# A change to a kernel

A Trainium2 kernel in Tile. Each change is traced through the code before it is run; then its result is given, and at the end why.

## The inputs

From the reference program:

~~~python
D_MODEL = 1024
BATCH = 1
SEQ = 1024
DEPTH = 1
DEC_BATCH = 1
DEC_SEQ = 32
PAST_LEN = 512
CHUNK = 64
N_HEADS = 16
HEAD_DIM = 64
ATTN_WIDTH = N_HEADS * HEAD_DIM
CONV_WIDTH = D_MODEL
CONV_K = 31
CONV_HIST = CONV_K - 1
Q_BLOCK = 128
EPS = 1e-6
OFF_Q = 0
OFF_K = OFF_Q + ATTN_WIDTH
OFF_V = OFF_K + ATTN_WIDTH
OFF_F = OFF_V + ATTN_WIDTH
OFF_GA = OFF_F + N_HEADS
OFF_UA = OFF_GA + ATTN_WIDTH
OFF_UB = OFF_UA + CONV_WIDTH
OFF_GB = OFF_UB + CONV_WIDTH
OFF_MA = OFF_GB + CONV_WIDTH
OFF_MB = OFF_MA + D_MODEL
IN_WIDTH = OFF_MB + D_MODEL
kernel_name = "fox_conformer_gated_hybrid_step"
_drawn_inputs = setup_inputs
def setup_inputs(seed: int = 0) -> dict:
    key = jax.random.key(seed)
    ks = jax.random.split(key, 20)
    nrm = lambda k, shape, scale: jax.random.normal(k, shape, jnp.float32) * scale
    return {
        "x_prompt": nrm(ks[0], (BATCH, SEQ, D_MODEL), 1.0),
        "x_sample": nrm(ks[1], (DEC_BATCH, DEC_SEQ, D_MODEL), 1.0),
        "cache_k": nrm(ks[2], (DEPTH, DEC_BATCH, PAST_LEN, N_HEADS, HEAD_DIM), 1.0),
        "cache_v": nrm(ks[3], (DEPTH, DEC_BATCH, PAST_LEN, N_HEADS, HEAD_DIM), 1.0),
        "cache_logf": jax.nn.log_sigmoid(nrm(ks[4], (DEPTH, DEC_BATCH, PAST_LEN, N_HEADS), 1.0) + 2.5),
        "state_conv": nrm(ks[5], (DEPTH, DEC_BATCH, CONV_HIST, CONV_WIDTH), 0.5),
        "norm_g": 1.0 + nrm(ks[6], (DEPTH, D_MODEL), 0.02),
        "w_in": nrm(ks[7], (DEPTH, D_MODEL, IN_WIDTH), D_MODEL ** -0.5),
        "b_f": jax.random.uniform(ks[8], (DEPTH, N_HEADS), jnp.float32, 1.0, 4.0),
        "q_g": 1.0 + nrm(ks[9], (DEPTH, HEAD_DIM), 0.02),
        "k_g": 1.0 + nrm(ks[10], (DEPTH, HEAD_DIM), 0.02),
        "w_dw": nrm(ks[11], (DEPTH, CONV_K, CONV_WIDTH), CONV_K ** -0.5),
        "b_dw": nrm(ks[12], (DEPTH, CONV_WIDTH), 0.02),
        "ln_g": 1.0 + nrm(ks[13], (DEPTH, CONV_WIDTH), 0.02),
        "ln_b": nrm(ks[14], (DEPTH, CONV_WIDTH), 0.02),
        "w_pa": nrm(ks[15], (DEPTH, ATTN_WIDTH, D_MODEL), ATTN_WIDTH ** -0.5),
        "w_pb": nrm(ks[16], (DEPTH, CONV_WIDTH, D_MODEL), CONV_WIDTH ** -0.5),
        "w_out": nrm(ks[17], (DEPTH, D_MODEL, D_MODEL), D_MODEL ** -0.5),
    }
def setup_inputs(seed=0):
    import zlib
    import numpy as np
    out = dict(_drawn_inputs(seed))
    spreads = {}
    factors = {'cache_logf': 6.42, 'q_g': 8.0, 'b_dw': 7.667, 'ln_g': 8.0, 'ln_b': 8.0}
    for name, (base, spread) in spreads.items():
        noise = np.random.default_rng([zlib.crc32(name.encode()), seed]).standard_normal(out[name].shape)
        drawn = base * np.exp(spread * noise) if base else spread * noise
        out[name] = __import__('jax').numpy.asarray(drawn.astype(out[name].dtype))
    for name, factor in factors.items():
        out[name] = (out[name] * factor).astype(out[name].dtype)
    return out
~~~

## The kernel

This version passes the check below. Parts that the changes do not touch are left out, as marked.

~~~python
from contextlib import ExitStack
import numpy as np
import concourse.bass as bass
import concourse.tile as tile
from concourse import mybir
F32 = mybir.dt.float32
F32R = mybir.dt.float32r
BF16 = mybir.dt.bfloat16
AF = mybir.ActivationFunctionType
ALU = mybir.AluOpType
AX = mybir.AxisListType
D = 1024
T = 1024
TS = 32
TT = T + TS
PAST = 512
H = 16
HD = 64
KT = 8
CH = 352
KC = 31
EPS = 1e-6
UW = 30 + T + 30 + TS
CW = T + 30 + TS
LNO = ((), (0,), (1, 2), (3,), (4, 5), (6,), (7,))
LNEXP, EXPTANH = "natural_log_exp_and_others", "exp_and_others"
R_U, R_V, R_QK, R_S, R_A = 0.25, 0.17, 0.19, 0.24, 0.165
HT = TT // 2
HC = HT // 2
SPAIRS = [(g, 2 * i) for g in ("gb", "mb") for i in range(4)]
FILLS = [("u", 4), ("ga", 1), ("ga", 2), ("ga", 3), ("u", 5), ("ga", 4), ("ga", 5), ("ga", 6), ("u", 6), ("ga", 7),
         ("ma", 0), ("ma", 1), ("u", 7), ("ma", 2), ("ma", 3), ("ma", 4), ("ma", 5),
         ("ma", 6), ("ma", 7)]
NWARM = 46
SAT = (2, 6, 10, 14)
SKEYS = PAST + TS
VC = 260
GROUPS = ("ua", "ub", "ga", "ma", "k", "q", "gb", "mb")
OUTW = ("pb", "pa", "out")
WIDX = {(g, f): i * 8 + f for i, g in enumerate(GROUPS + OUTW) for f in range(8)}
V_NG, V_BDW, V_LNG, V_LNB, V_QG, V_KG, V_WDW, V_BF = 0, 8, 16, 24, 32, 33, 34, 282
NV = 298
C_ID, C_CM, C_SM, C_BO = 0, 128, 256, 288
NCST = 416
WSP = ((0, 3), (3, 6), (6, 8))
XCH = ((0, 256), (256, 384), (640, 416))
def build(tc, xT, xt, wv, wf, ckT, cv, clT, stT, vec, cst, yT, kT, vO, lfO, cpT, csT):
    nc = tc.nc
    es = ExitStack()
    PS = bass.MemoryType.PSUM
    def pool(name, bufs=1, stack=es, **kw):
        return stack.enter_context(tc.tile_pool(name=name, bufs=bufs, reuse_waits="tile", **kw))
    dram = es.enter_context(tc.tile_pool(name="scr", bufs=1, space=bass.MemoryType.DRAM))
    s_q = dram.tile([2, D, T], F32, name="s_q")
    s_k = dram.tile([2, D, T], F32, name="s_k")
    s_v = dram.tile([8, 128, H, 128], F32, name="s_v")
    s_vs = dram.tile([TS, D], F32, name="s_vs")
    s_aq = dram.tile([H, 4, T], F32, name="s_aq")
    s_ak = dram.tile([H, 4, T], F32, name="s_ak")
    s_cs = dram.tile([H, SKEYS], F32, name="s_cs")
    s_g = {g: dram.tile([8, 128, TT], F32, name=f"s_{g}") for g in ("ma", "mb", "ga", "gb")}
    s_ya = dram.tile([8, 128, TT], F32, name="s_ya")
    s_y = dram.tile([8, 128, TT], F32, name="s_y")
    s_o = dram.tile([8, 128, TT], F32, name="s_o")
    s_m = dram.tile([128, TT], F32, name="s_m")
    cp = pool("cp")
    wp = pool("wp", 2)
    lnp = pool("lnp")
    mean = lnp.tile([128, TT], F32, name="mean")
    rstd = lnp.tile([128, TT], F32, name="rstd")
    rawp = [wp]
    wslot = [0, 1]
    def f32(ap):
        return ap.bitcast(F32)
    def big_tile(p, tag):
        return p.tile([128, D if p is wp else TT], F32, name=tag, tag=tag, bufs=1)
    def whole(t):
        return t[:, :D].rearrange("p (k n) -> p k n", k=KT)
    def load_raw(key, offset=2000):
        with tc.high_priority(offset=offset):
            rawp.append(rawp.pop(0))
            raw = whole(big_tile(rawp[-1], "raw"))
            nc.sync.dma_start(raw, wf[WIDX[key]])
        return raw
    def split_w(raw, offset=2000):
        with tc.high_priority(offset=offset):
            slot = wslot.pop(0)
            wslot.append(slot)
            wh = wp.tile([128, KT, 128], F32R, name="wh", tag=f"wh{slot}", bufs=1)
            nc.scalar.copy(wh, raw)
            wl = wp.tile([128, KT, 128], F32R, name="wl", tag=f"wl{slot}", bufs=1)
            for k0, k1 in WSP:
                nc.gpsimd.tensor_sub(wl[:, k0:k1, :], raw[:, k0:k1, :], f32(wh[:, k0:k1, :]))
        return wh, wl
# ... lines 95 to 103 left out
    late = []
    chores = []
    pace = {"tick": 0, "n": 0, "rate": 0.0, "credit": 0.0}
    def later(n, fn):
        pace["n"] += 1
        late.append((pace["tick"] + n, pace["n"], fn))
        late.sort(key=lambda e: e[:2])
    def beat():
        pace["tick"] += 1
        while late and late[0][0] <= pace["tick"]:
            late.pop(0)[2]()
        if taps or chores:
            pace["credit"] += pace["rate"]
        while pace["credit"] >= 0 and (taps or chores):
            if chores:
                cost, fn = chores.pop(0)
                fn()
            else:
                cost = taps.pop(0)() or 1.0
            pace["credit"] -= cost
    plan = []
    split = {}
    def fetch():
        if plan:
            key = plan.pop(0)
            split[key] = split_v(key[1]) if key[0] == "v" else split_w(load_raw(key))
    def steps(key, rh, rl, pspool, evac):
        w = split.pop(key) if key in split else split_w(load_raw(key))
        for c in range(3):
            ps = pspool.tile([128, CH], F32, name="pj", tag="pj")
            for kt in range(KT):
                mms(ps, w, rh, rl, csl(c), range(kt, kt + 1), kt == 0, kt == KT - 1)
                beat()
                if (c, kt) == (0, 5) and not split:
# ... lines 138 to 147 left out
    xh = xp.tile([128, KT, TT], F32R, name="xh", tag="h")
    xl = xp.tile([128, KT, TT], F32R, name="xl", tag="l")
    X = lambda kt, sl: xh[:, kt, sl]
    XL = lambda kt, sl: xl[:, kt, sl]
    sgs = []
    def t528():
        return sgs[0].tile([128, HT], F32, name="t", tag="t", bufs=6)
    def t352():
        if len(sgs) == 2:
            return sgs[1].tile([128, CH], F32, name="t", tag="t", bufs=3)
        return t528()[:, :CH]
    pps = ExitStack()
    pq = pool("pq", 1, stack=pps, space=PS)
    pjA = pool("pjA", 4, stack=pps, space=PS)
# ... lines 162 to 167 left out
    st = pool("st", 2, stack=pps, space=PS)
    tr = pool("tr", 1, stack=pps, space=PS)
    pcv = ExitStack()
    cvp = pool("cvp", 2, stack=pcv, side="right")
    us = {}
    taps = []
    pend = []
    def pump(n):
        for _ in range(min(n, len(taps))):
            taps.pop(0)()
    PCS = ((0, T, 0), (T + 30, TS, T))
    sides = {}
    def rounded(y):
        yr = cvp.tile([128, TT], F32R, name="shift", bufs=1)
        for o, n, a in PCS:
            nc.scalar.copy(yr[:, a:a + n], y[:, o:o + n])
        return yr
    def shift_of(yr):
# ... lines 186 to 188 left out
        with tc.high_priority(offset=3000):
# ... lines 190 to 195 left out
        sides["shift"] = shift
# ... lines 197 to 199 left out
    def from_shift(f, y):
        shift = sides["shift"]
        for o, n, a in PCS:
            nc.vector.tensor_sub(y[:, o:o + n], y[:, o:o + n], shift[:, a:a + n])
    def into_sums(f, y):
# ... lines 205 to 215 left out
        if f == 7:
            sides["ready"] = True
    def sums(f):
        return [lambda: from_shift(f, sides["y", f]), lambda: into_sums(f, sides["y", f])]
    def conv_taps(f):
        u = us.pop(f)
        def tap(i):
            w = vec_t[:, V_WDW + f * KC + i:V_WDW + f * KC + i + 1]
            if i == 0:
                y = sides["y", f] = cvp.tile([128, CW], F32, name="y", tag="y")
                nc.scalar.activation(y, u[:, 0:CW], AF.Identity, bias=vcol(V_BDW, f), scale=w)
                return 0.1
            y = sides["y", f]
            t = nc.vector.scalar_tensor_tensor(y, u[:, i:i + CW], w, y, op0=ALU.mult, op1=ALU.add)
            if "attention" in sides:
# ... lines 231 to 234 left out
        taps.extend(items[:4] + pend + items[4:])
        pend[:] = sums(f) if f else []
        if f == 7:
            taps.extend(pend)
# ... lines 239 to 242 left out
    def u_tile(f):
        if f > 2:
            pump(len(taps) - 66)
# ... lines 246 to 254 left out
    def u_steps(f, pj):
        u = u_tile(f)
        def ev_ub(c, sl, ps):
            for a, b in pieces(c * CH, CH):
                nc.scalar.copy(u[:, b], ps[:, a])
            if c == 2:
                for b in (slice(30, 30 + T), slice(60 + T, 60 + T + TS)):
                    sides["sigmoid"] = nc.scalar.activation(u[:, b], u[:, b], AF.Sigmoid)
# ... lines 263 to 282 left out
    xip = pool("xip", 1, stack=xi, side="right")
# ... lines 284 to 294 left out
    with tc.high_priority(offset=9000):
# ... lines 296 to 356 left out
    def x_split(c, ws, u, jobs):
# ... lines 358 to 360 left out
        def project(kt):
            for w, ps in zip(ws, pss):
                mms(ps[:, :n], w, X, XL, sl, range(kt, kt + 1), kt == 0, kt == KT - 1)
            if kt == KT - 1:
                for a, b in pieces(o, n):
                    nc.scalar.copy(u[:, b], pss[0][:, a])
# ... lines 367 to 372 left out
        for kt in range(KT):
# ... lines 374 to 378 left out
            nc.scalar.mul(xh[:, kt, sl], pt[:, :n], vcol(V_NG, kt))
            nc.vector.scalar_tensor_tensor(xl[:, kt, sl], pt[:, :n], vcol(V_NG, kt), f32(xh[:, kt, sl]),
# ... lines 381 to 384 left out
            if len(behind) > 2:
                behind.pop(0)()
# ... lines 387 to 390 left out
    def high(i, p):
        ks = slice(*WSP[p])
        nc.scalar.copy(ws0[i][0][:, ks, :], raws[i][:, ks, :])
    def low(i, p, eng):
        ks = slice(*WSP[p])
        eng.tensor_sub(ws0[i][1][:, ks, :], raws[i][:, ks, :], f32(ws0[i][0][:, ks, :]))
    part = cp.tile([128, 1], F32, name="part")
    squares(0)
    squares(1, sl=half[0])
    squares(1, False, half[1], part)
    nc.vector.tensor_add(rs9[:, 1:2], rs9[:, 1:2], part)
# ... lines 402 to 419 left out
    plan.extend([("ub", 1), ("ua", 1), ("v", 0), ("v", 1), ("ub", 2), ("ua", 2), ("v", 2), ("v", 3), ("ub", 3), ("ua", 3)])
    for f in range(8):
        plan.extend([("k", f), ("q", f)])
    plan.extend([("ga", 0), ("ub", 4)])
# ... lines 424 to 447 left out
    rawp.extend(pool(f"rx{i}", 1, stack=prw, side="right") for i in range(2))
    u_done(0)
    pv = ExitStack()
    zp = pool("zp", 1, stack=pv)
# ... lines 452 to 454 left out
    vp = pool("vp", 2, stack=pvw, side="right")
# ... lines 456 to 459 left out
    nc.vector.tensor_add(xsm, f32(xh[:, :, T:]), f32(xl[:, :, T:]))
    def split_v(c):
        wh2, wl2, raws2 = [], [], []
        for hf in range(2):
            with tc.high_priority(offset=1500):
                raw = vm[:, hf]
                nc.sync.dma_start(raw, wv[c, :, hf * 4:hf * 4 + 4, :])
                wh, wl = vwhs[:, 2 * (c % 2) + hf], vwls[:, 2 * (c % 2) + hf]
                nc.scalar.copy(wh, raw)
                for k in (0, 2):
                    nc.gpsimd.tensor_sub(wl[:, k:k + 2, :], raw[:, k:k + 2, :], f32(wh[:, k:k + 2, :]))
            wh2.append(wh)
            wl2.append(wl)
            raws2.append(raw)
        def running():
# ... lines 475 to 479 left out
            pace["credit"] -= 1.3
            later(4, lambda: gathered(ps))
        def gathered(ps):
            v4 = vm[:TS, 2]
            for j in range(4):
                nc.scalar.copy(v4[:, j, :], ps[32 * j:32 * j + 32, :VC])
# ... lines 486 to 490 left out
        later(14, running)
        return wh2, wl2
    pace["rate"] = R_U
    u_proj(1, pj)
    for c in range(4):
        if c == 2:
            pace["rate"] = R_U
            u_proj(2, pj)
            while ("y", 0) not in sides or len(taps) > 62:
                pump(1)
            yr = rounded(sides["y", 0])
            def shifted():
                shift_of(yr)
                taps[:0] = sums(0)
            later(9, shifted)
        pace["rate"] = R_V
        wh2, wl2 = split.pop(("v", c))
        for t in range(8):
            ps = pj.tile([128, 512], F32, name="pjv", tag="pj")
            n = 0
            for kt in range(KT):
                sl = slice(t * 128, t * 128 + 128)
                wh, wl = wh2[kt // 4][:, kt % 4, :], wl2[kt // 4][:, kt % 4, :]
                for a, b in ((xh[:, kt, sl], wh), (xl[:, kt, sl], wh), (xh[:, kt, sl], wl)):
# ... lines 515 to 520 left out
            nc.scalar.copy(vf, ps[:, :256])
            vb = vp.tile([128, 4, 128], F32R, name="vb", tag="vb", bufs=5)
            nc.scalar.copy(vb[:, :, 0:64], ps[:, :256].rearrange("p (h d) -> p h d", h=4))
            nc.scalar.copy(z[:, t, 4 * c:4 * c + 4], ps[:, 256:260])
# ... lines 525 to 529 left out
            later(3, low)
# ... lines 531 to 533 left out
    fp = pool("fp", 1, stack=pv)
# ... lines 535 to 537 left out
    def log_sigmoid():
# ... lines 539 to 558 left out
        chores.extend([(0.3, op) for op in ops] + [(0.0, forget_sums)])
    def forget_sums():
# ... lines 561 to 570 left out
        for c in range(3):
            later(14 * c + 8, lambda c=c: turned(c))
    def forget_rows(lfT):
# ... lines 574 to 591 left out
        def out():
            for dst, rows in ((s_aq, (on16, on16, ch, cl)), (s_ak, (nch, ncl, on16, on16))):
                for i, rw in enumerate(rows):
# ... lines 595 to 598 left out
        chores.extend(ops + [(0.0, out)])
    pqk = ExitStack()
    tp = pool("tp", 2, stack=pqk, side="right")
    def qk(g, f):
        gv, dst, smp = (vec_t[:, V_KG:V_KG + 1], s_k, ks_t) if g == "k" else (qg8, s_q, qs_t)
        qn = tp.tile([128, TT], F32, name="qn", tag="qn")
        def ev(c, sl, ps):
# ... lines 606 to 609 left out
            nc.scalar.copy(sqh, sqf)
            def low():
                nc.vector.tensor_sub(sql, sqf, f32(sqh))
            later(2, low)
            later(11, lambda: root(c, sl, ps, sqh, sql))
        def root(c, sl, ps, sqh, sql):
# ... lines 616 to 620 left out
            sides["exp"] = nc.scalar.activation(ri, ri, AF.Exp, scale=-0.5)
            def scaled():
                nc.vector.scalar_tensor_tensor(qn[:, sl], ps, gv, ri, op0=ALU.mult, op1=ALU.mult)
                later(6, lambda: out(c))
            later(4, scaled)
        def out(c):
# ... lines 627 to 630 left out
            nc.scalar.copy(qh[:, :n], qn[:, o])
# ... lines 632 to 637 left out
                nc.gpsimd.tensor_scalar(smp[:, f, :], qn[:, T:TT], 1.0, 1.0, op0=ALU.mult, op1=ALU.mult)
        proj((g, f), X, XL, pj, ev)
    def tables_again(last="sigmoid", tables=LNEXP):
        t = nc.scalar.preload_act_table_set(tables)
        tc.add_manual_dep(t.ins, sides[last].ins.name,
                          mybir.DependencyInfo(mybir.DependencyClass.NoSync, mybir.DependencyReason.DATA),
                          reason="tables behind another's")
        sides["tables"] = t
    def gate_steps(g, f, pj):
        def ev(c, sl, ps):
            t = t352()
            nc.scalar.copy(t, ps)
            nc.sync.dma_start(s_g[g][f, :, sl], t)
        return steps((g, f), X, XL, pj, ev)
    class Head:
        def __init__(self, h):
            self.h = h
        def load(self):
            h = self.h
            self.q = [hp.tile([n, T], F32R, name=a, tag=f"{a}{h % 2}", bufs=1)
                      for a, n in (("QA", 68), ("QB", 128), ("KA", 68), ("KB", 128))]
            QA, QB, KA, KB = self.q
            hs = slice(64 * h, 64 * h + 64)
            nc.sync.dma_start(f32(QB[0:64]), s_q[1, hs, :])
            nc.sync.dma_start(f32(QB[64:128]), s_q[0, hs, :])
            nc.sync.dma_start(f32(KB[0:64]), s_k[0, hs, :])
            nc.sync.dma_start(f32(KB[64:128]), s_k[1, hs, :])
            nc.sync.dma_start(f32(QA[0:64]), s_q[0, hs, :])
            nc.sync.dma_start(f32(QA[64:68]), s_aq[h])
            nc.sync.dma_start(f32(KA[0:64]), s_k[0, hs, :])
            nc.sync.dma_start(f32(KA[64:68]), s_ak[h])
            if h == 0:
                self.load_v()
        def load_v(self):
            h = self.h
            self.V = hp.tile([128, 8, 128], F32R, name="V", tag="V", bufs=1)
            nc.sync.dma_start(f32(self.V), s_v[:, :, h, :].rearrange("b t d -> t b d"))
    pace["rate"] = R_U
    u_proj(3, pj)
    tables_again()
    pace["rate"] = R_QK
    for f in range(8):
        if f == 6:
            assert not chores
            pv.close()
            p2 = ExitStack()
            hp = pool("hp", 1, stack=p2)
            sgs.extend((None, pool("sg", 1, stack=p2)))
            heads = [Head(h) for h in range(H)]
        qk("k", f)
        if f == 7:
            heads[0].load()
        qk("q", f)
        if f == 1:
            log_sigmoid()
    for _ in gate_steps("ga", 0, pj):
        pass
    while late:
        beat()
    tables_again("exp", EXPTANH)
    order.close()
    pqk.close()
# ... lines 700 to 706 stand in the diff
    pq = pool("pq", 1, stack=ppq, space=PS)
    pe = ExitStack()
    pe.enter_context(tc.manual_schedule(engines={E.PE}))
    pace["rate"] = R_A
    psS = pool("psS", 2, stack=ppq, space=PS)
    psT = pool("psT", 3, stack=ppq, space=PS)
    ap = pool("ap", 2, stack=p2, side="right")
    class FillBanks:
        n = 0
        def tile(self, *a, **k):
            self.n += 1
            if "drain" not in sides or self.n % 2:
                return pq.tile(*a, **k)
            return psT.tile([128, 512], F32, name="pj", tag="T")[:, :CH]
    pjF = FillBanks()
    def filler():
        for g, f in FILLS:
            if g == "u":
                yield from u_steps(f, pjF)
            else:
                yield from gate_steps(g, f, pjF)
    flow = filler()
    def fill(n):
        for _ in range(n):
            next(flow, None)
    class Sample:
        def __init__(self, g):
            self.g = g
        def load(self):
            g = self.g
            self.kc = kc = ap.tile([128, 2, PAST], F32, name="kc", tag="kc", bufs=1)
            nc.sync.dma_start(kc, ckT[2 * g:2 * g + 2].rearrange("a p n -> p a n"))
            self.vc = vc = ap.tile([128, 4, 256], F32, name="vc", tag="ot")
            nc.sync.dma_start(vc, cv[:, :, 256 * g:256 * g + 256])
            self.pf = pf = ap.tile([128, SKEYS], F32, name="pf", tag="pf", bufs=1)
            for j in range(4):
                nc.sync.dma_start(pf[32 * j:32 * j + 32, :], s_cs[4 * g + j:4 * g + j + 1, :].broadcast_to([32, SKEYS]))
        def scores(self):
            g, kc, pf = self.g, self.kc, self.pf
            ps = psS.tile([128, 2, 512], F32, name="psS", tag="S")
            for j in range(4):
                rows = slice(64 * (j % 2), 64 * (j % 2) + 64)
                q = qs_t[rows, 2 * g + j // 2, :]
                nc.tensor.matmul(ps[32 * j:32 * j + 32, 0, :], q, kc[rows, j // 2, :], start=True, stop=True)
                nc.tensor.matmul(ps[32 * j:32 * j + 32, 1, :TS], q, ks_t[rows, 2 * g + j // 2, :],
                                 start=True, stop=True)
            nc.vector.scalar_tensor_tensor(pf[:, :PAST], ps[:, 0, :], cq[:, g:g + 1], pf[:, :PAST],
                                           op0=ALU.add, op1=ALU.subtract)
            nc.vector.scalar_tensor_tensor(pf[:, PAST:], ps[:, 1, :TS], cq[:, g:g + 1], pf[:, PAST:],
                                           op0=ALU.add, op1=ALU.subtract)
            nc.vector.tensor_add(pf[:, PAST:], pf[:, PAST:], smask)
            nm = ap.tile([128, 3], F32, name="nm", tag="nm", bufs=6)
            nc.vector.tensor_reduce(nm[:, 0:1], pf, axis=AX.X, op=ALU.max, negate=True)
            nc.scalar.activation(pf, pf, AF.Exp, bias=nm[:, 0:1], accum_out=nm[:, 1:2])
            nc.vector.reciprocal(nm[:, 2:3], nm[:, 1:2])
            nc.vector.tensor_scalar(pf, pf, nm[:, 2:3], None, op0=ALU.mult)
        def turn(self):
            pf = self.pf
            self.pts = pts = ap.tile([128, 7, 128], F32, name="pts", tag="kc", bufs=1)
            g = self.g
            nc.gpsimd.memset(pts[:, 4:7, :], 0.0)
# ... lines 768 to 772 left out
            nc.scalar.copy(pts[:, 0:4, :], pt.rearrange("p (b q) -> p b q", b=4))
            pt = psT.tile([128, 512], F32, name="ptr2", tag="T")
            nc.tensor.transpose(pt[:TS, :128], pf[:, PAST:], ident)
            nc.scalar.copy(pts[:TS, 4, :], pt[:TS, :128])
        def values(self):
# ... lines 778 to 785 left out
            nc.scalar.copy(self.oq, po[:, :64])
        def finish(self):
# ... lines 788 to 791 left out
            nc.scalar.copy(os_t[0:64, 2 * g:2 * g + 2, :], p4[:, :, 0, :])
            nc.vector.tensor_copy(os_t[64:128, 2 * g:2 * g + 2, :], p4[:, :, 1, :])
    class Block:
        def __init__(self, head, i):
            self.head, self.i = head, i
        def scores(self):
            i = self.i
            QA, QB, KA, KB = self.head.q
# ... lines 800 to 815 left out
            with tc.issue_after(sides["tables"].ins):
                nc.scalar.activation(P[:, :nk].rearrange("p (b w) -> p b w", b=nb), ps[:, :nb, :w], AF.Exp,
                                     bias=nm[:, 0:1], accum_out=nm[:, 1:2])
            nc.vector.reciprocal(nm[:, 2:3], nm[:, 1:2])
            nc.gpsimd.tensor_scalar(P[:, :nk], P[:, :nk], nm[:, 2:3], 1.0, op0=ALU.mult, op1=ALU.mult)
        def turn(self):
            i, P = self.i, self.P
            if i % 2 == 0:
                tg = f"{(i // 2) % 2}"
                pth, ptl = [ap.tile([128, i + 2, 256], F32R, name=a, tag=a + tg, bufs=1) for a in ("pth", "ptl")]
                nc.gpsimd.memset(f32(pth[:, i + 1, 0:128]), 0.0)
                nc.gpsimd.memset(f32(ptl[:, i + 1, 0:128]), 0.0)
                self.head.p = pth, ptl
            self.p = self.head.p
            pth, ptl = self.p
            qo = slice((i % 2) * 128, (i % 2) * 128 + 128)
            for u in range((i + 4) // 4):
                nj = min(4, i + 1 - 4 * u)
                pt = psT.tile([128, 512], F32, name="ptr2", tag="T")
                for j in range(nj):
                    nc.tensor.transpose(pt[:, 128 * j:128 * j + 128],
                                        P[:, 128 * (4 * u + j):128 * (4 * u + j) + 128], ident)
                p3 = pt[:, :128 * nj].rearrange("p (j q) -> p j q", j=nj)
                js = slice(4 * u, 4 * u + nj)
                nc.scalar.copy(pth[:, js, qo], p3)
                nc.vector.tensor_sub(ptl[:, js, qo], p3, f32(pth[:, js, qo]))
        def values(self):
            if self.i % 2 == 0:
                return
            c, e = self.i // 2, self.head.h % 2
            pth, ptl = self.p
            V, ot = self.head.V, self.head.ot
            njb = 2 * c + 2
            po = psT.tile([128, 512], F32, name="po", tag="T")
            for j in range(njb):
                nc.tensor.matmul(po[:, :256], V[:, j, :], pth[:, j, :], start=(j == 0), stop=False)
                nc.tensor.matmul(po[:, :256], V[:, j, :], ptl[:, j, :], start=False, stop=(j == njb - 1))
            osl = slice(c * 256, c * 256 + 256)
            own = slice(64 * e, 64 * e + 64)
            oth = slice(64 - 64 * e, 128 - 64 * e)
            nc.scalar.copy(ot[own, osl], po[oth, :256])
            nc.vector.tensor_add(ot[own, osl], ot[own, osl], po[own, :256])
            if e == 1 and c == 3:
                nc.sync.dma_start(s_o[self.head.h // 2, :, :T], ot)
    seq = []
    for h in heads:
        seq += [Block(h, i) for i in range(8)]
        if h.h - 1 in SAT:
            seq.insert(len(seq) - 7, Sample(SAT.index(h.h - 1)))
    def start(b):
        if getattr(b, "i", 1) == 0:
            h = b.head
            if h.h % 2 == 0:
                h.ot = heads[h.h + 1].ot = ap.tile([128, T], F32, name="ot", tag="ot", bufs=2)
        b.scores()
    def pending(b):
        return isinstance(b, Sample) or b.i % 2
    def x32(eng, kt, hf):
        t, sl = t528(), slice(hf * HT, hf * HT + HT)
        eng.tensor_add(t, f32(xh[:, kt, sl]), f32(xl[:, kt, sl]))
        return t
    xf = []
    part = {}
    def high_of(i, j, t):
# ... lines 880 to 913 stand in the diff
            self.g, self.f = SPAIRS[k]
            self.ps = {}
            x = 2 + k % 2
            self.slots = x, 5 - x, wslot[0], wslot[1]
        def load(self):
            self.r0, self.r1 = load_raw((self.g, self.f)), load_raw((self.g, self.f + 1))
        def split(self, i, src, n=2):
            pool = wp if self.slots[i] < 2 else sfp
            wh, wl = [pool.tile([128, KT, 128], F32R, name=a, tag=f"{a}{self.slots[i]}", bufs=1) for a in ("wh", "wl")]
            nc.scalar.copy(wh[:, :4 * n, :], src)
            with tc.high_priority(offset=3000):
                for k in range(0, 4 * n, 4):
                    nc.gpsimd.tensor_sub(wl[:, k:k + 4, :], src[:, k:k + 4, :], f32(wh[:, k:k + 4, :]))
            self.w[i] = wh, wl
        def made(self, i):
            if i == 0:
                self.w = [None] * 4
                self.split(0, self.r0)
            elif i == 1:
                self.sa = whole(big_tile(srp, "sa"))
                nc.vector.tensor_add(self.sa[:, 4:, :], self.r1[:, :4, :], self.r1[:, 4:, :])
                nc.vector.tensor_sub(self.sa[:, :4, :], self.sa[:, 4:, :], self.r0[:, :4, :])
                pace["credit"] -= 0.9
            elif i == 2:
                self.split(1, self.sa)
            elif i == 3:
                sb = self.sb = whole(big_tile(srp, "sb"))
                nc.vector.tensor_sub(sb[:, :4, :], self.r0[:, :4, :], self.r1[:, :4, :])
                nc.vector.tensor_sub(sb[:, 4:, :], self.r0[:, 4:, :], self.sa[:, :4, :])
                pace["credit"] -= 0.9
            elif i == 4:
                self.split(2, self.sb)
            else:
                self.split(3, self.r1[:, 4:, :], 1)
        def product(self, i):
            tag, wi, half, mov = PRODUCTS[i]
            if i < 4:
                self.ps[tag] = ps4.tile([128, 2, 512], F32, name="ps4", tag=tag)
            ps = self.ps[tag]
            wh, wl = self.w[wi]
            for c in range(2):
                for kt in range(4):
                    h, l = mov(kt, c)
                    k = 4 * half + kt
                    for n, (a, x) in enumerate(((wh, h), (wl, h), (wh, l))):
                        nc.tensor.matmul(ps[:, c, :HC], a[:, k, :], x, start=(i < 4 and kt == 0 and n == 0),
                                         stop=(kt == 3 and n == 2), skip_group_check=(i >= 4))
                    beat()
                    yield
            later(2, lambda: self.evac(i, ps[:, :, :HC]))
        def evac(self, i, ps):
            two = lambda t: t.rearrange("p (c n) -> p c n", c=2)
            if i == 0:
                self.u = pup.tile([128, HT], F32, name="pu", tag="pu")
                nc.scalar.copy(two(self.u), ps)
                return
            if i == 4:
                t = t528()
                nc.scalar.copy(two(t), ps)
                self.out(0, 0, t)
                return
            pace["credit"] -= 0.43
            if i == 1:
                nc.vector.tensor_add(two(self.u), two(self.u), ps)
            elif i == 2:
                self.v = t528()
                nc.vector.tensor_add(two(self.v), two(self.u), ps)
            elif i == 3:
                nc.vector.tensor_add(two(self.v), two(self.v), ps)
                self.out(1, 1, self.v)
            else:
                t = t528()
                nc.vector.tensor_add(two(t), two(self.u), ps)
                self.out(0, 1, t) if i == 5 else self.out(1, 0, t)
        def out(self, m, hf, t):
            nc.sync.dma_start(s_g[self.g][self.f + m, :, hf * HT:hf * HT + HT], t)
    def part_of(kt0, hf):
        o = hf * HT
        return lambda kt, c: [x[:, kt0 + kt, o + c * HC:o + c * HC + HC] for x in (xh, xl)]
    def form(i):
# ... lines 994 to 1011 stand in the diff
            i = (2, 1, 0, 3)[f // 2]
            slots[f // 2] = (ar if i < 3 else ar2).tile([128, 2, 2, TT], F32R, name="ah", tag=f"s{i}")
        return slots[f // 2][:, 0, f % 2, :], slots[f // 2][:, 1, f % 2, :]
    def big(name):
        return bg.tile([128, TT], F32, name=name, tag="big")
    halves_of = {}
    def a_load(f, a, g):
        nc.sync.dma_start(g, s_g["ga"][f])
        nc.sync.dma_start(a[:, :T], s_o[f, :, :T])
        halves_of[f] = a, g
    def a_make(f):
        a, g = halves_of.pop(f)
        nc.scalar.activation(g, g, AF.Silu)
        nc.vector.tensor_copy(a[:, T:], os_t[:, f, :])
        nc.vector.tensor_mul(a, a, g)
        h, l = slot_of(f)
        nc.scalar.copy(h, a)
        nc.vector.tensor_sub(l, a, f32(h))
    fill(8)
    start(seq[0])
    fill(4)
    start(seq[1])
    start(seq[2])
    for n, b in enumerate(seq):
        if n + 3 < len(seq):
            start(seq[n + 3])
        if n + 5 < len(seq) and getattr(seq[n + 5], "i", 1) == 0:
            seq[n + 5].head.load()
        if n + 6 < len(seq) and isinstance(seq[n + 6], Sample):
            seq[n + 6].load()
        if isinstance(b, Sample):
            fill(4)
# ... lines 1044 to 1050 stand in the diff
        if n >= 3 and isinstance(seq[n - 3], Sample):
            seq[n - 3].finish()
        if n >= 2 and getattr(seq[n - 2], "i", 0) == 7 and seq[n - 2].head.h + 1 < H:
            heads[seq[n - 2].head.h + 1].load_v()
    split["ma", 7] = split_w(load_raw(("ma", 7)))
    for b in seq[-2:]:
        if pending(b):
            b.values()
    p2.close()
    pe.close()
    order = ExitStack()
    order.enter_context(tc.manual_schedule(engines={E.PE, E.DVE, E.Activation}))
    sgs[:] = [pool("sgS")]
    ar = pool("ar", 1)
    pS = ExitStack()
    rss = [pool(f"rs{i}", 1, stack=pS) for i in range(2)]
    rawp.extend(rss)
# ... lines 1068 to 1094 stand in the diff
        elif n == 2:
            later(2, lambda: a_make(0))
            later(3, lambda: a_load(2, big_tile(srp, "sa"), big_tile(srp, "sb")))
            later(6, lambda: a_make(1))
            later(7, lambda: a_load(3, big_tile(rss[0], "raw"), big_tile(rss[1], "raw")))
        elif n == 4:
            rawp[:] = [wp]
            later(1, lambda: a_make(2))
            later(2, lambda: a_load(4, big_tile(srp, "sa"), big_tile(srp, "sb")))
            later(5, lambda: a_make(3))
            later(6, lambda: a_load(5, big_tile(rss[0], "raw"), big_tile(rss[1], "raw")))
        elif n == 5:
            raw = load_raw(("pa", 0))
            later(1, lambda: split.update({("pa", 0): split_w(raw)}))
        elif n == 6:
            later(1, lambda: a_make(4))
            later(6, lambda: a_make(5))
    pace["rate"] = R_S
    for k, p in enumerate(pairs):
# ... lines 1114 to 1128 stand in the diff
                    nxt.load()
                for m, (ai, at) in enumerate(((3, 2), (4, 1), (5, 2), (5, 4), (6, 2))):
                    if ai == i:
                        later(at, lambda m=m: nxt.made(m))
            else:
                last_pair(n, i)
            for _ in p.product(i):
                pass
    while late:
        beat()
    order.close()
    pS.close()
    pcv.close()
    rawp[:] = [wp]
    ar2 = pool("ar2", 1)
    p3 = ExitStack()
    es.enter_context(tc.manual_schedule(engines={E.PE}))
    pq = pool("pq", 1, stack=p3, space=PS)
    pj3 = pool("pj3", 7, stack=p3, space=PS)
    class Banks3:
        n = 0
        def tile(self, *a, **k):
            self.n += 1
            return (pq if self.n % 8 == 0 else pj3).tile(*a, **k)
    pjC = Banks3()
    pap = ExitStack()
    bg = pool("bg", 5, stack=pap, side="right")
    sg2 = pool("sg2", 4, stack=p3, side="right")
    rawp.extend(pool(f"rw{i}", 1, stack=p3, side="right") for i in range(2))
    def layernorm():
        shift = big("shift")
        nc.sync.dma_start(shift, s_m)
        def over_channels(acc):
            for c in range(3):
                pm = pjC.tile([128, CH], F32, name="pj", tag="pj")
                nc.tensor.matmul(pm, ones_f, acc[:, csl(c)], start=True, stop=True)
                yield csl(c), pm
        for sl, pm in over_channels(mean):
            nc.scalar.mul(mean[:, sl], pm, 1.0 / D)
        for sl, pm in over_channels(rstd):
            t = sg2.tile([128, CH], F32, name="sma", tag="sma")
            nc.scalar.activation(t, mean[:, sl], AF.Square)
            nc.vector.scalar_tensor_tensor(rstd[:, sl], pm, 1.0 / D, t, op0=ALU.mult, op1=ALU.subtract)
            nc.vector.tensor_add(mean[:, sl], mean[:, sl], shift[:, sl])
            nc.vector.tensor_scalar(rstd[:, sl], rstd[:, sl], EPS, None, op0=ALU.add)
        y, v = big("root"), big("var")
        nc.scalar.activation(y, rstd, AF.Ln)
        nc.scalar.activation(y, y, AF.Exp, scale=-0.5)
        nc.vector.tensor_copy(v, rstd)
        newton(rstd, v, y)
    chl = []
    def ln_out(f):
        y, g = big("y3"), big("g3")
        nc.sync.dma_start(y, s_y[f])
        nc.sync.dma_start(g, s_g["gb"][f])
        nc.vector.tensor_sub(y, y, mean)
        nc.vector.tensor_mul(y, y, rstd)
        nc.scalar.activation(y, y, AF.Silu, bias=vcol(V_LNB, f), scale=vcol(V_LNG, f))
        nc.scalar.activation(g, g, AF.Silu)
        nc.vector.tensor_mul(y, y, g)
        if not chl:
            chl.append(xp.tile([128, KT, TT], F32R, name="c_h", tag="h"))
            chl.append(xp.tile([128, KT, TT], F32R, name="c_l", tag="l"))
        nc.scalar.copy(chl[0][:, f, :], y)
        nc.gpsimd.tensor_sub(chl[1][:, f, :], y, f32(chl[0][:, f, :]))
    for f in (6, 7):
# ... lines 1195 to 1201 left out
    def outproj(g, rh, rl, mk, between=lambda f: None):
        w = split.pop((g, 0)) if (g, 0) in split else split_w(load_raw((g, 0)))
# ... lines 1204 to 1208 left out
        with tc.high_priority(offset=4000):
# ... lines 1210 to 1214 left out
    def mk_pa(f):
        sma = [sg2.tile([128, CH], F32, name="sma", tag="sma") for _ in range(3)]
        for c in range(3):
            nc.sync.dma_start(sma[c], s_g["ma"][f, :, csl(c)])
# ... lines 1219 to 1223 left out
    def halves():
        at = dict(slots)
        return [lambda kt, sl, h=h: at[kt // 2][:, h, kt % 2, sl] for h in (0, 1)]
    outproj("pa", *halves(), mk_pa, ln_step)
    ch_, cl_ = chl
    def mk_pb(f):
# ... lines 1230 to 1235 left out
        def ev(c, sl, ps):
            nc.vector.scalar_tensor_tensor(smb[:, sl], smb[:, sl], 1.0, ps, op0=ALU.add, op1=ALU.mult)
            nc.vector.tensor_add(smb[:, sl], smb[:, sl], ya[:, sl])
            nc.scalar.copy(h[:, sl], smb[:, sl])
# ... lines 1240 to 1257 left out
def layouts(x_prompt, x_sample, cache_k, cache_v, cache_logf, state_conv, norm_g, w_in, b_f, q_g, k_g,
# ... lines 1259 to 1265 left out
    off = {"q": 0, "k": D, "v": 2 * D, "f": 3 * D, "ga": 3 * D + H, "ua": 4 * D + H, "ub": 5 * D + H,
           "gb": 6 * D + H, "ma": 7 * D + H, "mb": 8 * D + H}
# ... lines 1268 to 1321 left out
~~~

## The check

Each version is built for the chip and then run in the instruction-level simulator with its race detector on. The run must end, and the outputs must be finite and agree with the reference within bounds. A version can fail by a data race, a semaphore race, a deadlock, NaN or inf, wrong values, a read of memory that it has not written, or a refusal by the build. The simulator fills memory that was never written with NaN and refuses most reads of bytes that still belong to an earlier tile. Tile gives a tile its slot at its first write; tiles of one tag take their slots in the order in which the code first writes them, while other ready work may be reordered; a deadlock over slots is found when the kernel is built. The race detector takes semaphore waits and drains, with what follows from them, as order. Queue order serves between TensorE's matmuls and transposes, except in the row-tile case below; on another engine it does not order a compute instruction's write after an earlier compute instruction's read, whatever the distance. It also counts as data races, when nothing orders them, two engines on one PSUM bank and 32-partition quadrant, reads included; two matmuls from different row tiles of one tiling mode into one bank and quadrant; and two Pool instructions in which different Q7 cores both read or both write the same 16 partitions, the cores being counted from each operand's start partition. A wait on an engine's compute instruction covers its earlier compute instructions. Most reads of SBUF or PSUM bytes last written under another tensor's name are refused, padding included.

## Change 1, to the kernel above

~~~diff
--- before.py
+++ after.py
@@ -700,7 +700,7 @@
     prw.close()
     pps.close()
     rawp[:] = [wp]
-    sides["attention"] = True
+    sides["attention"] = True; print("ATT", len(taps), pace["credit"])
     ones_f = cp.tile([128, 128], F32, name="ones_f", tag="ob")
     nc.gpsimd.memset(ones_f, 1.0)
     ppq = ExitStack()
@@ -880,34 +880,31 @@
         nc.scalar.copy(xf[i][:, 0, j, :], t)
     def low_of(i, j, t):
         nc.vector.tensor_sub(xf[i][:, 1, j, :], t, f32(xf[i][:, 0, j, :]))
-    def form_adds(j):
-        part[j] = x32(nc.gpsimd, j, 1), x32(nc.gpsimd, j + 4, 1)
-    def form_sums(j, fourth):
-        b12, b22 = part[j]
+    def form_sums(j):
+        b12 = x32(nc.vector, j, 1)
         b11 = x32(nc.vector, j, 0)
         nc.vector.tensor_sub(b11, b12, b11)
         high_of(1, j, b11)
+        b22 = x32(nc.vector, j + 4, 1)
+        nc.vector.tensor_sub(third[j], b22, b12)
         nc.vector.tensor_sub(b22, b22, b11)
         high_of(2, j, b22)
         part[j] = b11, b22
-        if fourth:
-            b21 = x32(nc.vector, j + 4, 0)
-            nc.vector.tensor_sub(b21, b21, b22)
-            high_of(0, j, b21)
-            part[j] = b11, b22, b21
+    def form_fourth(j):
+        b21 = x32(nc.vector, j + 4, 0)
+        nc.vector.tensor_sub(b21, b21, part[j][1])
+        high_of(0, j, b21)
+        part[j] += b21,
     def form_lows(j):
         for i, t in zip((1, 2, 0), part.pop(j)):
             low_of(i, j, t)
-    def fourth_adds(j):
-        t2 = t528()
-        nc.gpsimd.tensor_add(t2, f32(xf[2][:, 0, j, :]), f32(xf[2][:, 1, j, :]))
-        part[j] = t2, x32(nc.vector, j + 4, 0)
-    def fourth_form(j):
-        t2, b21 = part[j]
-        nc.vector.tensor_sub(b21, b21, t2)
-        high_of(0, j, b21)
-    def fourth_low(j):
-        low_of(0, j, part.pop(j)[1])
+    third = {}
+    def third_high():
+        for j in range(4):
+            nc.scalar.copy(xh[:, j, HT:], third[j])
+    def third_low():
+        for j in range(4):
+            nc.vector.tensor_sub(xl[:, j, HT:], third[j], f32(xh[:, j, HT:]))
     class Pair:
         def __init__(self, k):
             self.k = k
@@ -994,18 +991,6 @@
         return lambda kt, c: [xf[i][:, a, kt, c * HC:c * HC + HC] for a in (0, 1)]
     PRODUCTS = (("a", 0, 0, part_of(0, 0)), ("b", 1, 0, form(2)), ("c", 1, 1, form(1)), ("d", 2, 0, part_of(0, 1)),
                 ("a", 0, 1, part_of(4, 0)), ("c", 2, 1, part_of(4, 1)), ("d", 3, 0, form(0)))
-    third = {}
-    def third_sums(js, eng):
-        for j in js:
-            third[j] = x32(eng, j, 1), x32(nc.gpsimd, j + 4, 1)
-    def third_form(js):
-        for j in js:
-            t, b = third[j]
-            nc.vector.tensor_sub(t, b, t)
-            nc.scalar.copy(xh[:, j, HT:], t)
-    def third_low(js):
-        for j in js:
-            nc.vector.tensor_sub(xl[:, j, HT:], third[j][0], f32(xh[:, j, HT:]))
     slots = {}
     def slot_of(f):
         if f % 2 == 0:
@@ -1044,7 +1029,7 @@
             b.turn()
         else:
             b.turn()
-            if b.i < 7 or b.head.h % 2 == 0:
+            if b.i < 7:
                 fill(4)
         if n >= 2 and pending(seq[n - 2]):
             seq[n - 2].values()
@@ -1068,27 +1053,27 @@
     srp = pool("srp", 1, stack=pS)
     sfp = pool("sfp", 1, stack=pS)
     pup = pool("pup", 1, stack=pS)
-    sides["drain"] = True
+    sides["drain"] = True; print("DRAIN", len(taps), pace["credit"], pace["tick"])
     xf.extend(ar.tile([128, 2, 4, HT], F32R, name="xf", tag=f"s{i}") for i in range(3))
     pairs = [Pair(k) for k in range(len(SPAIRS))]
-    pace["credit"] = -9.0
-    form_adds(0)
+    pace["credit"] = -24.0
+    later(1, pairs[0].load)
     for j in range(4):
-        later(8 * j + 2, lambda j=j: form_sums(j, j < 2))
-        if j < 3:
-            later(8 * j + 4, lambda j=j: form_adds(j + 1))
-        later(8 * j + 6, lambda j=j: form_lows(j))
-    later(10, pairs[0].load)
-    for i, at in enumerate((22, 25, 27, 35, 37)):
+        if j % 2 == 0:
+            t3 = big_tile(srp, "sb") if j == 0 else big_tile(rss[1], "raw")
+        third[j] = t3[:, (j % 2) * HT:(j % 2) * HT + HT]
+        later(18 * j + 2, lambda j=j: form_sums(j))
+        later(18 * j + 7, lambda j=j: form_fourth(j))
+        later(18 * j + 12, lambda j=j: form_lows(j))
+    for i, at in enumerate((30, 46, 50)):
         later(at, lambda i=i: pairs[0].made(i))
-    later(39, lambda: third_sums((0, 1), nc.gpsimd))
     for _ in flow:
         pass
     ppq.close()
-    ps4 = pool("ps4", 1, stack=pS, space=PS)
+    print("PS4", pace["tick"], len(late));ps4 = pool("ps4", 1, stack=pS, space=PS)
     def last_pair(n, i):
         if n == 0:
-            pump(len(taps))
+            print("LEFT", len(taps), pace["credit"]); pump(len(taps))
             a_load(0, big_tile(srp, "sa"), big_tile(srp, "sb"))
         elif n == 1:
             a_load(1, big_tile(rss[0], "raw"), big_tile(rss[1], "raw"))
@@ -1114,15 +1099,11 @@
         nxt = pairs[k + 1] if k + 1 < len(pairs) else None
         later(2, lambda: p.made(5))
         if k == 0:
-            pace["credit"] -= 8.0
-            later(1, lambda: third_form((0, 1)))
-            later(3, lambda: (third_low((0, 1)), third_sums((2, 3), nc.vector)))
-            later(8, lambda: third_form((2, 3)))
-            later(10, lambda: third_low((2, 3)))
-            for j in (2, 3):
-                later(8 * j, lambda j=j: fourth_adds(j))
-                later(8 * j + 5, lambda j=j: fourth_form(j))
-                later(8 * j + 8, lambda j=j: fourth_low(j))
+            pace["credit"] -= 3.0
+            later(1, third_high)
+            later(3, third_low)
+            later(9, lambda: p.made(3))
+            later(11, lambda: p.made(4))
         for n, i in enumerate(range(7) if nxt else (0, 1, 2, 3, 5, 6, 4)):
             if nxt:
                 if i == 0:
~~~

### Trace

1. The diff in order.
- Prints are added at "ATT", "DRAIN", "PS4" and "LEFT".
- `form_adds`, `fourth_adds`, `fourth_form` and `fourth_low` go. `form_sums`, `form_fourth` and `form_lows` now cover all four j on DVE, using tag "t" (6 slots) and `xf` tags s0 to s2.
- `third` becomes halves of two big tiles, tag "sb" in `srp` and tag "raw" in `rss[1]`. `third_high` and `third_low` write `xh`/`xl[:, j, HT:]`.
- The fill condition becomes `if b.i < 7:`, so filler steps move from the attention loop into the drain.
- The drain's `later` ticks and credit change, and `pairs[0].load` moves to tick 1.
- In pair 0, `made(3)` and `made(4)` move into the pair loop.

2. Arithmetic of the forms. b11 becomes b12 - b11. `third[j]` = b22 - b12 is taken before b22 is reduced by b11, which equals the old `tensor_sub(t, b, t)`. b21 is x - b22, where the old code rebuilt b22 from `xf[2]`. `part[j] += b21,` appends to a tuple, and `zip((1, 2, 0), ...)` matches the order b11, b22, b21. The operands are SBUF fp32 on DVE, and the ACT copy writes F32R as before. This closes.

3. Space for `third`. `big_tile` outside `wp` has TT = 1056 columns and HT = 528, so the halves are 0:528 and 528:1056. Both are written by `form_sums` before `third_high` reads them. Product "d" (i = 3) reads the new right half, and `third_low` at tick 3 of pair 0 comes before it (product 3 starts after 24 ticks). This closes.

4. Tag "t". Each j takes b12, b11, b22 and b21. b12 is free after the `third` subtraction, and the other three are free after `form_lows` ten ticks later. Filler tiles are freed by their stores. Three long-lived tiles out of six leave room. This closes.

5. How many filler steps remain at the drain? `steps` makes 3 x 8 = 24 beats per weight. FILLS holds 7 ga, 8 ma and 4 u entries. A u entry is two weights (its body is partly left out), so the total is 15 x 24 + 4 x 48 = 552.
- Before: 8 + 4, plus four Samples x 4, plus 120 blocks x 4 = 508, leaving 44. The old last drain tick of 39 fits that.
- After: 112 blocks x 4 + 28 = 476, leaving 76. The new last tick, 18*3+12 = 66, also fits.

6. Where does 476 fall? Running sums are u4 48, ga1-3 120, u5 168, ga4-6 240, u6 288, ga7 312, ma0-1 360, u7 408, ma2 432, ma3 456, ma4 480. The loop now ends 20 steps into ma4. Before, 508 lay 4 steps into ma6 (504 to 528). So `split["ma", 7] = split_w(load_raw(("ma", 7)))` used to come when only ma7 remained to be loaded. It now comes with ma5 and ma6 unstarted.

7. Which slots do these splits take? `slot = wslot.pop(0)` and `wslot.append(slot)` alternate two tags, each with `bufs=1`. Call ma4's slot a.
- Before: ma6 a, ma7 b, with ma5's use of b over. Sound.
- Now, if ma5 is not already split: ma4 a, ma7 b (explicit, before `p2.close()`), ma5 a at tick 4, ma6 b at tick 28.
- ma6's `wh` therefore shares a single-slot tag with ma7's `wh`, which is first written earlier in the code and not yet read.

8. Can that wait end? ma6's `nc.scalar.copy(wh, raw)` needs ma7's `wh` released, which takes ma7's matmuls. TensorE is under `manual_schedule` (`E.PE` in both `pe` and `order`), so ma7's matmuls follow ma6's 24 steps. Those read ma6's `wh`, which cannot be written. ACT cannot skip either, being manual in `order`. That is a cycle over slots: ma6 weights -> release of ma7 weights -> ma7 matmuls -> ma6 matmuls -> ma6 weights.

9. Could a prefetch of ma5 break the pattern? In `steps`, `if (c, kt) == (0, 5) and not split:` heads a left-out body, where `fetch()` is the plausible call. If ma5 were fetched during ma4, the order would be ma4 a, ma5 b, ma7 a, ma6 b, with no cycle. `fetch` needs entries in `plan`. The printed extensions end with `plan.extend([("ga", 0), ("ub", 4)])`, where ub 4 is just the first filler weight, and `filler` adds none. In the attention phase ACT is not manual, so `load_raw` and `split_w` at priority offset 2000 can move ahead unaided, which is a reason for the plan to stop there. On the printed lines ma5 is not prefetched. Lines 424 to 447 could still extend the plan.

10. Could ma6 be prefetched in the drain instead? With ma7 in `split`, `not split` is false, so no fetch happens at (0, 5) of ma5. ma6 goes through `else split_w(load_raw(key))`. This leaves step 8 standing.

11. Remaining places, briefly.
- `rawp` rotates by two extra loads in the drain (ma5, ma6), so raw slots shift for the pairs. Reads of an older raw, such as `made(3)` after `nxt.load()`, only hold back an SP DMA, since the release waits for all accessors and none of them needs that DMA.
- Pair 0's `sb` is first written after `third_low` is traced.
- Left-over taps are run by `pump(len(taps))` in `last_pair`.
- Product 1 reads `xf[2]` and `w[1]`. `form_lows(3)` at 66 and `made(2)` at 50 both lie inside the 76 ticks.
None of these produces a race or stale data.

12. Weighing. The new arithmetic and buffers hold. The moved fills bring forward the point in the filler at which ma7 takes its weight slot, and ma6 then needs that same slot ahead of ma7's matmuls in fixed TensorE order. With the plan as printed this is certain on any schedule and is found when the kernel is built. The forecast is a deadlock over slots; the doubt is a hidden prefetch of ma5, which would turn the alternation and leave the version sound.

Verdict before the run: it deadlocks (chance of passing: 27 in 100).

### Result

The version deadlocked.

~~~text
DeadlockException: Deadlock detected!
Tile raw_11210 (needed by I-11211, InstDMACopy from kernel.py::83) is waiting for a slot of tag 'raw' (without tag= or offset=, a tile's tag is its name) of pool 'wp' (bufs=1); all of that tag's slots are held by raw_11069.
Tile raw_11444 (needed by I-11445, InstDMACopy from kernel.py::83) is waiting for a slot of tag 'raw' (without tag= or offset=, a tile's tag is its name) of pool 'rs0' (bufs=1); all of that tag's slots are held by raw_11071.
If the tiles on a line above must be live at the same time, raise bufs= for their tag or give some of them another tag.
  line 1299, in kernel: with tile.TileContext(nc, schedule_with_timeline_sim=True) as tc:
~~~

## Trying a fix

The message's first line fits ma6's raw: with `if b.i < 7:`, ma5 and ma6 both load in the drain. `later(1, pairs[0].load)` takes wp (raw_11069) and rs0 (raw_11071), ma5 then rs1, and ma6 wp again (raw_11210). raw_11069 is released only by `made(3)`, now in pair 0 on manual DVE behind products whose matmuls follow ma6's on manual PE: a cycle. raw_11444 is pair 1's `r0`, behind pair 0's `r1`, a consequence. Step 11 dismissed this wait. Step 8's cycle over the weight slot remains behind it. The repair must split in filler order and leave ma7 a raw slot: ma5 splits early, ma6's raw enters wp before the pair, and ma7 uses rs1 before `third[2]`, first written at tick 38.

~~~diff
--- before.py
+++ after.py
@@ -1038,5 +1038,6 @@
         if n >= 2 and getattr(seq[n - 2], "i", 0) == 7 and seq[n - 2].head.h + 1 < H:
             heads[seq[n - 2].head.h + 1].load_v()
-    split["ma", 7] = split_w(load_raw(("ma", 7)))
+    split["ma", 5] = split_w(load_raw(("ma", 5)))
+    raw6 = load_raw(("ma", 6))
     for b in seq[-2:]:
         if pending(b):
@@ -1058,5 +1059,7 @@
     pairs = [Pair(k) for k in range(len(SPAIRS))]
     pace["credit"] = -24.0
-    later(1, pairs[0].load)
+    later(6, lambda: split.update({("ma", 6): split_w(raw6)}))
+    later(7, pairs[0].load)
+    later(31, lambda: split.update({("ma", 7): split_w(load_raw(("ma", 7)))}))
     for j in range(4):
         if j % 2 == 0:
~~~

ma4 ends at tick 4 and ma5 at 28, so the splits at 6 and 31 reuse slots whose matmuls precede them. Raws go wp for ma6, then wp and rs0 for pair 0, rs1 for ma7; the weight-slot parity is kept and no tile is added. Pair 1 now loads into wp and rs0, released by `made(3)` and `made(5)` before its own `made(0)`. The risk is the six slots of tag "t" and left-out lines; a pass is likelier. Chance of passing: 73 in 100.

The patched version passed the check.

The patch cures the fault for the check; the patched version was not run on a chip. "released only by `made(3)`" is false: `made(0)` and `made(1)` read `r0` too. "behind products" is false for DVE: the first evacuation comes at tick 10, after `made(3)`. The weight-slot cycle was never shown alone, and neither hunk was tested alone. It gives up `ma7`'s split before the drain and delays pair 0's load to tick 7; the prints stay.

## Why change 1 failed

The rule comes from the code and the message: a single-slot tile is released by all its readers, and an engine in `manual_schedule` keeps the traced order. The cycle closes already at `made(0)`, at tick 30. Its `nc.scalar.copy` of `r0` stands on ACT behind `ma6`'s `split_w` copy, traced at tick 28. That copy waits for its DMA, the DMA for `r0`'s slot in `wp`, and `r0`'s release for `made(0)`. `made(3)` on DVE adds a second path: it stands behind `third_low`, whose write of `xl` waits for the filler matmuls that read it.

Before the change, 508 steps ran ahead of the drain. `ma6` was already loaded and `ma7` split, so no filler load followed `pairs[0].load`.

On a chip. The build stops while the instructions are being ordered, so no program exists and nothing reaches a chip.

The trace in hindsight. The forecast of a deadlock was right, but the trace blamed the `wh` tag, while the message names `raw`. Steps 5 and 6 (476 steps, 76 left, `ma5` and `ma6` loaded in the drain) hold and lead to it.

The `rawp` item of step 11 is false where it says "only hold back an SP DMA" and "none of them needs that DMA": `ma6`'s copy needs that DMA, and `made(0)`'s copy of `r0` stands behind it on ACT.

The `wh` cycle of steps 7 and 8 holds on the printed lines but is not shown by the run; the patched version splits in the order `ma5`, `ma6`, `ma7` and lacks it. Step 9 rested on left-out lines; the message speaks against a prefetch of `ma5`, since `ma6`'s raw would then have gone to `rs1` and not to `wp`. Step 2 is loose in one remark: the old code rebuilt b22 from `xf[2]` only for j of 2 and 3, in `fourth_adds`; the arithmetic closes either way.

To carry over. When filler work is moved past an early load in a rotation of single-slot buffers, list every later load with its pool and check whether a fixed-order engine must use the new tile before any one of the old tile's readers.
